# A change to a kernel

A Trainium2 kernel in Tile. Each change is traced through the code before it is run; then its result is given, and at the end why.

## The inputs

From the reference program:

~~~python
D_MODEL = 1024
BATCH = 1
SEQ = 1024
DEPTH = 1
CHUNK = 64
EPS = 1e-6
SSD_WIDTH = D_MODEL
SSD_HEAD_DIM = 64
SSD_HEADS = SSD_WIDTH // SSD_HEAD_DIM
SSD_GROUPS = 2
SSD_STATE = 128
SSD_CONV = 4
SSD_XBC = SSD_WIDTH + 2 * SSD_GROUPS * SSD_STATE
SC_WIDTH = D_MODEL
SC_GROUPS = 16
SC_CONV = 3
MIX_WIDTH = SSD_WIDTH + SC_WIDTH
IN_SIZES = (SSD_WIDTH, SSD_XBC, SSD_HEADS, SC_WIDTH, SC_WIDTH, SC_WIDTH)
IN_COLS = SSD_WIDTH + SSD_XBC + SSD_HEADS + 3 * SC_WIDTH
FFN_HIDDEN = 2816
FFN_CONV = 3
DT_MIN = 0.001
DT_MAX = 0.1
kernel_name = "hybrid_ssd_shortconv_adaln_block"
_first_inputs = setup_inputs
_narrow_inputs = setup_inputs
~~~

The reference program's inputs, by name, type and shape:

~~~text
x: float32 [1, 1024, 1024]
c: float32 [1, 1024]
w_ada: float32 [1, 1024, 6144]
b_ada: float32 [1, 6144]
norm1_w: float32 [1, 1024]
w_in: float32 [1, 1024, 5648]
ssd_conv_w: float32 [1, 4, 1536]
ssd_conv_b: float32 [1, 1536]
dt_bias: float32 [1, 16]
a_log: float32 [1, 16]
d_skip: float32 [1, 16]
ssd_norm_w: float32 [1, 1024]
sc_conv_w: float32 [1, 3, 1024]
sc_norm_w: float32 [1, 1024]
w_out: float32 [1, 2048, 1024]
norm2_w: float32 [1, 1024]
w_up: float32 [1, 1024, 5632]
ffn_conv_w: float32 [1, 3, 5632]
ffn_conv_b: float32 [1, 5632]
w_down: float32 [1, 2816, 1024]
final_norm_w: float32 [1024]
~~~

## The kernel

This version passes the check below.

~~~python
from contextlib import ExitStack
import numpy as np
import concourse.bass as bass
import concourse.tile as tile
from concourse import mybir
from concourse._compat import with_exitstack
F32 = mybir.dt.float32
F32R = mybir.dt.float32r
I32 = mybir.dt.int32
AF = mybir.ActivationFunctionType
ALU = mybir.AluOpType
P = 128
T = 1024
D = 1024
ND = D // P
NT = T // P
NH = 16
HD = 64
NF = 22
EPS = 1e-6
V_N1, V_CW, V_CB, V_SW, V_SN, V_YN, V_N2 = 0, 8, 56, 68, 92, 100, 108
V_FW, V_FB, V_C, V_BA = 116, 248, 292, 300
NV = 348
C_ID, C_CC, C_IN, C_SU, C_ON, C_SEL, C_SI = 0, 128, 256, 384, 512, 640, 642
NC = 658
@with_exitstack
def block_kernel(ctx: ExitStack, tc: tile.TileContext, x, crow, w_adat, w_gate, b_gate, w_m, w_z, w_dt,
                 w_out, w_up, w_down, vecs, rows, fnw, consts, out):
    nc = tc.nc
    PSUM = bass.MemoryType.PSUM
    left, right = "left", "right"
    pc = ctx.enter_context(tc.tile_pool(name="pc", bufs=1, side=left))
    ph = ctx.enter_context(tc.tile_pool(name="ph", bufs=16, side=left))
    pw = ctx.enter_context(tc.tile_pool(name="pw", bufs=4, side=left))
    pt = ctx.enter_context(tc.tile_pool(name="pt", bufs=4, side=left))
    pd = ctx.enter_context(tc.tile_pool(name="pd", bufs=1, space=bass.MemoryType.DRAM))
    pg = ctx.enter_context(tc.tile_pool(name="pg", bufs=2, space=PSUM))
    ps = ctx.enter_context(tc.tile_pool(name="ps", bufs=4, space=PSUM))
    uid = [0]
    def nm(s):
        uid[0] += 1
        return f"{s}{uid[0]}"
    def big():
        return pg.tile([P, T], F32, tag="pg", name=nm("pg"))
    def bank():
        return ps.tile([P, 512], F32, tag="ps", name=nm("ps"))
    def hpage():
        return ph.tile([P, T], F32R, tag="H", name=nm("H"))
    def tpage(dt=F32):
        return pt.tile([P, T], dt, tag="T", name=nm("T"))
    def rawpage():
        return pw.tile([P, 1024], F32, tag="raw", bufs=3, name=nm("raw"))
    vec = pc.tile([P, NV], F32, name="vec")
    nc.sync.dma_start(vec, vecs)
    cst = pc.tile([P, NC], F32, name="cst")
    rw = pc.tile([P, 3, NH], F32, name="rw")
    ident = cst[:, C_ID:C_ID + P]
    ones = cst[:, C_ON:C_ON + P]
    def col(i):
        return vec[:, i:i + 1]
    def rsqrt(src, n, inv):
        def t_():
            return pc.tile([P, n], F32, tag=f"rs{n}", bufs=3 if n > 16 else 8, name=nm("rs"))
        v, y, t = t_(), t_(), t_()
        nc.vector.tensor_scalar(v, src, inv, EPS, op0=ALU.mult, op1=ALU.add)
        nc.vector.tensor_scalar(y.bitcast(I32), v.bitcast(I32), -0.5, 0x5F3759DF,
                                op0=ALU.mult, op1=ALU.add)
        if n == 1:
            w = t_()
            nc.vector.tensor_scalar(w, v, -0.5, None, op0=ALU.mult)
        for _ in range(3):
            if n == 1:
                nc.vector.tensor_scalar(t, y, y, w, op0=ALU.mult, op1=ALU.mult)
                nc.vector.scalar_tensor_tensor(y, t, 1.5, y, op0=ALU.add, op1=ALU.mult)
            else:
                nc.vector.tensor_tensor(t, y, y, op=ALU.mult)
                nc.vector.scalar_tensor_tensor(t, t, -0.5, v, op0=ALU.mult, op1=ALU.mult)
                nc.vector.scalar_tensor_tensor(y, t, 1.5, y, op0=ALU.add, op1=ALU.mult)
        return y
    def split(hi, lo, src, scale=None):
        if scale is None:
            nc.scalar.activation(hi, src, AF.Copy)
            nc.vector.tensor_tensor(lo, src, hi.bitcast(F32), op=ALU.subtract)
        else:
            nc.scalar.activation(hi, src, AF.Copy, scale=scale)
            nc.vector.scalar_tensor_tensor(lo, src, scale, hi.bitcast(F32), op0=ALU.mult,
                                           op1=ALU.subtract)
    def mm3(o, ah, al, bh, bl, start, stop):
        nc.tensor.matmul(o, ah, bh, start=start, stop=False)
        nc.tensor.matmul(o, ah, bl, start=False, stop=False)
        nc.tensor.matmul(o, al, bh, start=False, stop=stop)
    def gemm_ct(w, hT, lT):
        o = big()
        wh = w[0].rearrange("p (k c) -> p k c", c=P)
        wl = w[1].rearrange("p (k c) -> p k c", c=P)
        for hf in range(2):
            s = slice(hf * 512, hf * 512 + 512)
            for k in range(ND):
                mm3(o[:, s], wh[:, k, :], wl[:, k, :], hT[k][:, s], lT[k][:, s],
                    k == 0, k == ND - 1)
        return o
    def load_w(src, fold=None, pool=None):
        raw = rawpage()
        nc.sync.dma_start(raw, src)
        if fold is not None:
            r2 = raw.rearrange("p (k c) -> p k c", c=512)
            nc.vector.tensor_tensor(r2, r2, fold.unsqueeze(1).to_broadcast([P, 2, 512]),
                                    op=ALU.mult)
        pool = pool or pw
        h = pool.tile([P, 1024], F32R, tag="wh", bufs=None if pool is pw else 2, name=nm("wh"))
        l = pool.tile([P, 1024], F32R, tag="wl", bufs=None if pool is pw else 2, name=nm("wl"))
        split(h, l, raw)
        return h, l
    cact = pc.tile([P, ND], F32, name="cact")
    nc.scalar.activation(cact, vec[:, V_C:V_C + ND], AF.Silu)
    def crow_in(t):
        nc.sync.dma_start(t, crow.partition_broadcast(P))
        nc.scalar.activation(t, t, AF.Silu)
        return t
    def mod_tile(name):
        return pc.tile([P, ND], F32, name=name)
    def mod_sum(t, sec, k, cr, raw=None):
        raw = rawpage() if raw is None else raw
        nc.sync.dma_start(raw, w_adat[sec * ND + k])
        nc.vector.scalar_tensor_tensor(raw, raw, 1.0, cr, op0=ALU.mult, op1=ALU.mult,
                                       accum_out=t[:, k:k + 1])
    def mod_shift(t, k, n, sec):
        b = V_BA + sec * ND + k
        nc.vector.tensor_tensor(t[:, k:k + n], t[:, k:k + n], vec[:, b:b + n], op=ALU.add)
    def mod_scale(t, k, n, sec, nv):
        mod_shift(t, k, n, sec)
        nc.vector.scalar_tensor_tensor(t[:, k:k + n], t[:, k:k + n], 1.0,
                                       vec[:, nv + k:nv + k + n], op0=ALU.add, op1=ALU.mult)
    def gate_init(acc, i):
        nc.gpsimd.memset(acc, 0.0)
        nc.sync.dma_start(acc[0:1, :], b_gate[i:i + 1, :])
    def gate_step(acc, i, k):
        raw = rawpage()
        nc.sync.dma_start(raw, w_gate[i, k])
        nc.vector.scalar_tensor_tensor(acc, raw, cact[:, k:k + 1], acc, op0=ALU.mult,
                                       op1=ALU.add)
    def gate_row(grow, acc):
        for hf in range(2):
            o = bank()
            nc.tensor.matmul(o, ones, acc[:, hf * 512:hf * 512 + 512], start=True, stop=True)
            nc.scalar.activation(grow[:, hf * 512:hf * 512 + 512], o, AF.Copy)
    px = tc.alloc_tile_pool(name="px", bufs=1, side=right)
    X = px.tile([P, NT, D], F32, name="X")
    a1 = tc.alloc_tile_pool(name="a1", bufs=1, side=right)
    ssq = pc.tile([P, NT], F32, name="ssq")
    A1c, sh1 = mod_tile("A1c"), mod_tile("sh1")
    cr = crow_in(tpage())
    b1p = mod_tile("b1p")
    nc.gpsimd.tensor_scalar(b1p, vec[:, V_BA + ND:V_BA + 2 * ND], 1.0, None, op0=ALU.add)
    def bcpage():
        return a1.tile([P, T], F32, tag="BC", bufs=4, name=nm("bc"))
    def mod1(k):
        mod_sum(A1c, 1, k, cr, bcpage())
        nc.vector.tensor_scalar(A1c[:, k:k + 1], A1c[:, k:k + 1], b1p[:, k:k + 1], col(V_N1 + k),
                                op0=ALU.add, op1=ALU.mult)
        mod_sum(sh1, 0, k, cr, bcpage())
        nc.gpsimd.tensor_tensor(sh1[:, k:k + 1], sh1[:, k:k + 1], col(V_BA + k), op=ALU.add)
    def xload(q):
        for c in range(q * 4, q * 4 + 4):
            nc.sync.dma_start(X[:, c, :], x[c * P:(c + 1) * P, :])
    def xnorm(q):
        for c in range(q * 4, q * 4 + 4):
            junk = a1.tile([P, D], F32, tag="seg", bufs=2, name=nm("junk"))
            nc.scalar.activation(junk, X[:, c, :], AF.Square, accum_out=ssq[:, c:c + 1])
        r = rsqrt(ssq[:, q * 4:q * 4 + 4], 4, 1.0 / D)
        for i in range(4):
            c = q * 4 + i
            if q == 0:
                nc.vector.tensor_scalar(X[:, c, :], X[:, c, :], r[:, i:i + 1], None, op0=ALU.mult)
            else:
                nc.scalar.activation(X[:, c, :], X[:, c, :], AF.Copy, scale=r[:, i:i + 1])
    xload(0)
    nc.sync.dma_start(cst, consts)
    mod1(0)
    xnorm(0)
    w8 = [load_w(w_m[8])]
    xload(1)
    xnorm(1)
    hT, lT = [hpage() for k in range(ND)], [hpage() for k in range(ND)]
    g8 = [big(), big()]
    def gpart(j, k, q):
        s = slice(q * 512, q * 512 + 512)
        ks = slice(k * P, (k + 1) * P)
        mm3(g8[j][:, s], w8[j][0][:, ks], w8[j][1][:, ks], hT[k][:, s], lT[k][:, s],
            k == 0, k == ND - 1)
    for k in range(ND):
        if k:
            mod1(k)
        xf = tpage()
        for q in range(2):
            s = slice(q * 512, q * 512 + 512)
            o = bank()
            for i in range(4):
                nc.tensor.transpose(o[:, i * P:(i + 1) * P],
                                    X[:, q * 4 + i, k * P:(k + 1) * P], ident)
            nc.scalar.activation(xf[:, s], o, AF.Identity, scale=A1c[:, k:k + 1],
                                 bias=sh1[:, k:k + 1])
            split(hT[k][:, s], lT[k][:, s], xf[:, s])
            gpart(0, k, q)
        if k == 0:
            w8.append(load_w(w_m[9]))
            nc.sync.dma_start(rw, rows.partition_broadcast(P))
            wdr = a1.tile([P, ND, NH], F32, tag="cb", bufs=2, name="wdr")
            nc.sync.dma_start(wdr, w_dt)
            wdt = a1.tile([P, ND, 2 * NH], F32R, tag="tp", bufs=1, name="wdt")
            split(wdt[:, :, 0:NH], wdt[:, :, NH:2 * NH], wdr)
    for k in range(ND):
        for q in range(2):
            gpart(1, k, q)
    odt = [bank(), bank()]
    for k in range(ND):
        for q in range(2):
            s = slice(q * 512, q * 512 + 512)
            nc.tensor.matmul(odt[q][:2 * NH, :], wdt[:, k, :], hT[k][:, s], start=k == 0,
                             stop=False)
            nc.tensor.matmul(odt[q][:2 * NH, :], wdt[:, k, :], lT[k][:, s], start=False,
                             stop=k == ND - 1)
    def gate1():
        acc = tpage()
        gate_init(acc, 0)
        for k in range(ND):
            gate_step(acc, 0, k)
            yield acc
    dts = a1.tile([2 * NH, T], F32, tag="seg", bufs=2, name="dts")
    for hf in range(2):
        nc.vector.tensor_copy(dts[:, hf * 512:hf * 512 + 512], odt[hf][:2 * NH, :])
    o = bank()
    for c in range(NT):
        nc.tensor.matmul(o[:, c * NH:(c + 1) * NH], dts[:, c * P:(c + 1) * P],
                         cst[:2 * NH, C_SI:C_SI + NH], start=True, stop=True)
    CH = NT * NH
    def sm(name):
        return pc.tile([P, CH], F32, name=name)
    def hb(a):
        return a.unsqueeze(1).to_broadcast([P, NT, NH])
    def v3(a):
        return a.rearrange("p (c h) -> p c h", h=NH)
    dt, ccv, Ein, Dec, Cd = sm("dt"), sm("ccv"), sm("Ein"), sm("Dec"), sm("Cd")
    aneg = pc.tile([P, NH], F32, name="aneg")
    tmp = tpage().rearrange("p (i c) -> p i c", c=CH)
    xr, e, u, s2, q, ac, ccT = [tmp[:, i, :] for i in range(7)]
    nc.vector.tensor_tensor(v3(xr), v3(o[:, 0:CH]), hb(rw[:, 0, :]), op=ALU.add)
    nc.scalar.activation(e, xr, AF.Abs)
    nc.scalar.activation(e, e, AF.Exp, scale=-1.0)
    nc.scalar.activation(aneg, rw[:, 1, :], AF.Exp)
    nc.vector.tensor_scalar(u, e, 2.0, None, op0=ALU.add)
    nc.vector.reciprocal(u, u)
    nc.vector.tensor_tensor(u, u, e, op=ALU.mult)
    nc.vector.tensor_tensor(s2, u, u, op=ALU.mult)
    nc.vector.tensor_scalar(q, s2, 1.0 / 15, 1.0 / 13, op0=ALU.mult, op1=ALU.add)
    for d in (11, 9, 7, 5, 3, 1):
        nc.vector.tensor_tensor(q, q, s2, op=ALU.mult)
        nc.vector.tensor_scalar(q, q, 1.0 / d, None, op0=ALU.add)
    nc.vector.tensor_tensor(q, q, u, op=ALU.mult)
    nc.vector.tensor_scalar(xr, xr, 0.0, None, op0=ALU.max)
    nc.vector.scalar_tensor_tensor(dt, q, 2.0, xr, op0=ALU.mult, op1=ALU.add)
    nc.vector.tensor_scalar(aneg, aneg, -1.0, None, op0=ALU.mult)
    nc.vector.tensor_tensor(v3(ac), v3(dt), hb(aneg), op=ALU.mult)
    o = bank()
    for i, cc in enumerate((C_CC, C_IN, C_SU, C_ON)):
        nc.tensor.matmul(o[:, i * P:(i + 1) * P], cst[:, cc:cc + P], ac, start=True, stop=True)
    nc.vector.tensor_copy(ccv, o[:, 0:P])
    for i, d in ((1, Ein), (2, Dec), (3, Cd)):
        nc.scalar.activation(d, o[:, i * P:(i + 1) * P], AF.Exp)
    o = bank()
    nc.tensor.transpose(o[:, 0:P], ccv, ident)
    nc.scalar.activation(ccT, o[:, 0:P], AF.Copy)
    ccd = pd.tile([CH * P], F32, name="ccd")
    nc.sync.dma_start(ccd.rearrange("(p t) -> p t", t=P), ccT)
    B = [None, None]
    Cm = [None, None]
    def to_time(t, j):
        for q in range(2):
            o = bank()
            for i in range(4):
                c = q * 4 + i
                nc.tensor.transpose(o[:, i * P:(i + 1) * P], t[:, c * P:(c + 1) * P], ident)
            nc.scalar.activation(X[:, q * 4:q * 4 + 4, j * P:(j + 1) * P],
                                 o.rearrange("p (c d) -> p c d", d=P), AF.Copy)
    late = []
    def flush():
        while late:
            late.pop(0)()
    for j in (8, 9, 10, 11, 0, 1, 2, 3, 4, 5, 6, 7):
        g = g8[j - 8] if j in (8, 9) else gemm_ct(load_w(w_m[j]), hT, lT)
        flush()
        if j < 8:
            t = tpage()
        else:
            t = bcpage()
            (B if j < 10 else Cm)[j % 2] = t
        w = [col(V_CW + i * 12 + j) for i in range(4)]
        nc.scalar.activation(t, g, AF.Identity, scale=w[3], bias=col(V_CB + j))
        for i in (1, 2, 3):
            nc.vector.scalar_tensor_tensor(t[:, i:], g[:, :T - i], w[3 - i], t[:, i:],
                                           op0=ALU.mult, op1=ALU.add)
        nc.scalar.activation(t, t, AF.Silu)
        if j < 8:
            late.append(lambda t=t, j=j: to_time(t, j))
    stat = pc.tile([P, NT, 16], F32, name="stat")
    yd = [pd.tile([P, T], F32, name=f"yd{j}") for j in range(8)]
    def shortconv(j):
        w = [col(V_SW + i * 8 + j) for i in range(3)]
        g = gemm_ct(load_w(w_m[20 + j]), hT, lT)
        flush()
        pr = tpage()
        nc.scalar.activation(pr, g, AF.Copy)
        g = gemm_ct(load_w(w_m[28 + j]), hT, lT)
        nc.vector.tensor_tensor(pr, g, pr, op=ALU.mult)
        ac = tpage()
        nc.scalar.activation(ac, pr, AF.Copy, scale=w[2])
        for i in (1, 2):
            nc.vector.scalar_tensor_tensor(ac[:, i:], pr[:, :T - i], w[2 - i], ac[:, i:],
                                           op0=ALU.mult, op1=ALU.add)
        g = gemm_ct(load_w(w_m[12 + j]), hT, lT)
        nc.vector.tensor_tensor(ac, g, ac, op=ALU.mult)
        nc.scalar.activation(pr, ac, AF.Square)
        nc.sync.dma_start(yd[j], ac)
        def stats():
            o = bank()
            for c in range(NT):
                nc.tensor.matmul(o[:, 2 * c:2 * c + 2], pr[:, c * P:(c + 1) * P],
                                 cst[:, C_SEL:C_SEL + 2], start=True, stop=True)
            nc.vector.tensor_copy(stat[:, :, 2 * j:2 * j + 2],
                                  o[:, 0:16].rearrange("p (c g) -> p c g", g=2))
        late.append(stats)
    state = [None, None]
    def ssd(c):
        for g in range(2):
            cs = slice(c * P, (c + 1) * P)
            gs = slice(g * 512, (g + 1) * 512)
            i0 = c * NH + g * 8
            seg = a1.tile([P, 8, P], F32, tag="seg", bufs=2, name=nm("seg"))
            nc.sync.dma_start(seg.rearrange("p h t -> p (h t)"),
                              ccd[i0 * P:(i0 + 8) * P].partition_broadcast(P))
            for h in range(8):
                cv = ccv[:, i0 + h:i0 + h + 1]
                nc.vector.tensor_scalar(seg[:, h, :], seg[:, h, :], cv, cv, op0=ALU.min,
                                        op1=ALU.subtract)
            nc.scalar.activation(seg, seg, AF.Exp)
            o = bank()
            nc.tensor.matmul(o[:, 0:P], B[g][:, cs], Cm[g][:, cs], start=True, stop=True)
            nc.tensor.transpose(o[:, P:2 * P], B[g][:, cs], ident)
            cb = a1.tile([P, P], F32, tag="cb", bufs=2, name=nm("cb"))
            nc.vector.tensor_tensor(cb, o[:, 0:P], cst[:, C_IN:C_IN + P], op=ALU.mult)
            bt = a1.tile([P, P], F32, tag="bt", bufs=2, name=nm("bt"))
            nc.scalar.activation(bt, o[:, P:2 * P], AF.Copy)
            nc.vector.tensor_tensor(seg, seg, cb.unsqueeze(1).to_broadcast([P, 8, P]),
                                    op=ALU.mult)
            def hv(a):
                return a.rearrange("p (h d) -> p h d", d=HD)
            def hc(a):
                return a[:, i0:i0 + 8].unsqueeze(2).to_broadcast([P, 8, HD])
            xd = a1.tile([P, 512], F32, tag="xd", bufs=1, name=nm("xd"))
            nc.vector.tensor_tensor(hv(xd), hv(X[:, c, gs]), hc(dt), op=ALU.mult)
            y = bank()
            for h in range(8):
                nc.tensor.matmul(y[:, h * HD:(h + 1) * HD], seg[:, h, :],
                                 xd[:, h * HD:(h + 1) * HD], start=True, stop=True)
            xg = X[:, c, gs]
            nc.gpsimd.tensor_tensor(hv(xg), hv(xg),
                                    rw[:, 2, g * 8:g * 8 + 8].unsqueeze(2).to_broadcast(
                                        [P, 8, HD]), op=ALU.mult)
            nc.vector.tensor_tensor(xg, y, xg, op=ALU.add)
            if c > 0:
                yo = bank()
                nc.tensor.matmul(yo, Cm[g][:, cs], state[g], start=True, stop=True)
                tp = a1.tile([P, 512], F32, tag="tp", bufs=1, name=nm("tp"))
                nc.vector.tensor_tensor(hv(tp), hv(yo), hc(Ein), op=ALU.mult)
                nc.vector.tensor_tensor(xg, xg, tp, op=ALU.add)
            if c < NT - 1:
                dx = a1.tile([P, 512], F32, tag="dx", bufs=1, name=nm("dx"))
                nc.vector.tensor_tensor(hv(dx), hv(xd), hc(Dec), op=ALU.mult)
                so = bank()
                nc.tensor.matmul(so, bt, dx, start=True, stop=True)
                ns = a1.tile([P, 512], F32, tag="st", bufs=3, name=nm("st"))
                if c == 0:
                    nc.scalar.activation(ns, so, AF.Copy)
                else:
                    nc.vector.tensor_tensor(hv(ns), hv(state[g]), hc(Cd), op=ALU.mult)
                    nc.vector.tensor_tensor(ns, so, ns, op=ALU.add)
                state[g] = ns
    flush()
    g1 = gate1()
    gacc = None
    for j in range(8):
        ssd(j)
        shortconv(j)
        for _ in range(2):
            gacc = next(g1, gacc) if j >= 4 else None
    a1.release()
    pxa = ctx.enter_context(tc.tile_pool(name="pxa", bufs=1, side=left, reuse_waits="tile"))
    xa = [pxa.tile([P, D], F32, name=f"xa{c}") for c in range(NT)]
    grow = pxa.tile([P, D], F32, name="grow")
    yss = pc.tile([P, 2 * NT], F32, name="yss")
    rd = pd.tile([16, T], F32, name="rd")
    A2c, sh2 = mod_tile("A2c"), mod_tile("sh2")
    def sc_stats():
        o = bank()
        nc.tensor.transpose(o[:, 0:P], rst, ident)
        rsT = pc.tile([P, P], F32, name="rsT")
        nc.scalar.activation(rsT, o[:, 0:P], AF.Copy)
        for c in range(NT):
            nc.sync.dma_start(rd[:, c * P:(c + 1) * P], rsT[c * 16:(c + 1) * 16, :])
    with tc.tile_pool(name="az", bufs=2, side=right, reuse_waits="tile") as az:
        for g in range(2):
            gs = slice(g * 512, (g + 1) * 512)
            wz = [load_w(w_z[g, i]) for i in range(4)]
            if g == 0:
                cr = crow_in(tpage())
            for tg in range(4):
                os_ = [bank(), bank()]
                for k in range(ND):
                    wh = wz[k // 2][0][:, (k % 2) * 512:(k % 2) * 512 + 512]
                    wl = wz[k // 2][1][:, (k % 2) * 512:(k % 2) * 512 + 512]
                    for i in range(2):
                        c = tg * 2 + i
                        cs = slice(c * P, (c + 1) * P)
                        mm3(os_[i], hT[k][:, cs], lT[k][:, cs], wh, wl, k == 0, k == ND - 1)
                for i in range(2):
                    c = tg * 2 + i
                    zt = az.tile([P, 512], F32, tag="zt", name=nm("zt"))
                    nc.scalar.activation(zt, os_[i], AF.Silu)
                    nc.vector.tensor_tensor(X[:, c, gs], X[:, c, gs], zt, op=ALU.mult)
                    nc.scalar.activation(zt, X[:, c, gs], AF.Square,
                                         accum_out=yss[:, g * NT + c:g * NT + c + 1])
                if g == 0 and tg == 0:
                    flush()
                    rst = rsqrt(stat.rearrange("p c g -> p (c g)"), P, 1.0 / 64)
                if g == 0 and tg == 2:
                    sc_stats()
                    gate_row(grow, gacc)
                mod_sum(A2c, 4, g * 4 + tg, cr)
                mod_sum(sh2, 3, g * 4 + tg, cr)
    mod_scale(A2c, 0, ND, 4, V_N2)
    mod_shift(sh2, 0, ND, 3)
    for c in range(NT):
        nc.sync.dma_start(xa[c], x[c * P:(c + 1) * P, :])
    h2, l2 = [None] * ND, [None] * ND
    b = tc.alloc_tile_pool(name="b", bufs=1, side=right, reuse_waits="tile")
    def sc_tile(j):
        yt, rt = tpage(), tpage()
        nc.sync.dma_start(yt, yd[j])
        for q in range(2):
            nc.sync.dma_start(rt[q * 64:(q + 1) * 64, :], rd[2 * j + q, :].partition_broadcast(64))
        nc.vector.scalar_tensor_tensor(yt, yt, col(V_SN + j), rt, op0=ALU.mult, op1=ALU.mult)
        h, l = hpage(), hpage()
        split(h, l, yt)
        return h, l
    def ssd_norm(g):
        r = rsqrt(yss[:, g * NT:(g + 1) * NT], NT, 1.0 / 512)
        for c in range(NT):
            v = X[:, c, g * 512:(g + 1) * 512]
            nc.vector.tensor_scalar(v, v, r[:, c:c + 1], None, op0=ALU.mult)
    def ssd_tile(j):
        h, l = (tpage(F32R), tpage(F32R)) if j >= 6 else (hpage(), hpage())
        for q in range(2):
            o = bank()
            for i in range(4):
                nc.tensor.transpose(o[:, i * P:(i + 1) * P],
                                    X[:, q * 4 + i, j * P:(j + 1) * P], ident)
            s = slice(q * 512, q * 512 + 512)
            split(h[:, s], l[:, s], o, scale=col(V_YN + j))
        return h, l
    gacc = b.tile([P, D], F32, name="gacc")
    def prep_y(kg):
        if kg >= 2:
            return [sc_tile(kg * 4 - 8 + i) for i in range(4)]
        return [ssd_tile(kg * 4 + i) for i in range(4)]
    def prep_w(kg, hf):
        return [load_w(w_out[kg, hf, i], fold=grow[:, hf * 512:hf * 512 + 512])
                for i in range(2)]
    def part(c, hf, ys, w):
        o = bank()
        for k in range(4):
            cs = slice(c * P, (c + 1) * P)
            ks = slice((k % 2) * 512, (k % 2) * 512 + 512)
            mm3(o, ys[k][0][:, cs], ys[k][1][:, cs], w[k // 2][0][:, ks], w[k // 2][1][:, ks],
                k == 0, k == 3)
        v = xa[c][:, hf * 512:hf * 512 + 512]
        nc.vector.tensor_tensor(v, o, v, op=ALU.add)
    order = (2, 3, 0, 1)
    ys = prep_y(2)
    ws = [prep_w(2, 0), prep_w(2, 1)]
    gate_init(gacc, 1)
    for n in range(3):
        for c in range(NT):
            part(c, 0, ys, ws[0])
            if n == 2:
                gate_step(gacc, 1, c)
        if n < 2:
            ssd_norm(n)
        y2 = prep_y(order[n + 1])
        w0 = prep_w(order[n + 1], 0)
        for c in range(NT):
            part(c, 1, ys, ws[1])
        ys, ws = y2, [w0, prep_w(order[n + 1], 1)]
    gate_row(grow, gacc)
    b.release()
    px.release()
    with tc.tile_pool(name="b2", bufs=1, side=right, reuse_waits="tile") as b:
        for k in range(ND):
            h2[k], l2[k] = hpage(), hpage()
        for q in range(2):
            xn = []
            for i in range(4):
                c = q * 4 + i
                if i % 2 == 0:
                    for hf in range(2):
                        part(c, hf, ys, ws[hf])
                        part(c + 1, hf, ys, ws[hf])
                t = b.tile([P, D], F32, tag="xn", bufs=4, name=nm("xn"))
                sq = pc.tile([P, 1], F32, tag="sq1", bufs=4, name=nm("sq1"))
                nc.scalar.activation(t, xa[c], AF.Square, accum_out=sq)
                r = rsqrt(sq, 1, 1.0 / D)
                nc.scalar.activation(t, xa[c], AF.Copy, scale=r)
                xn.append(t)
            for k in range(ND):
                o = bank()
                for i in range(4):
                    nc.tensor.transpose(o[:, i * P:(i + 1) * P],
                                        xn[i][:, k * P:(k + 1) * P], ident)
                s = slice(q * 512, q * 512 + 512)
                f = b.tile([P, 512], F32, tag="f", bufs=2, name=nm("f"))
                nc.scalar.activation(f, o, AF.Identity, scale=A2c[:, k:k + 1],
                                     bias=sh2[:, k:k + 1])
                split(h2[k][:, s], l2[k][:, s], f)
        wu = [load_w(w_up[i], pool=b) if i < 2 else None for i in range(2)]
    with tc.tile_pool(name="f", bufs=8, side=right, reuse_waits="tile") as pf:
        def conv(src, j):
            g = gemm_ct(wu[src] if src < 2 else load_w(w_up[src]), h2, l2)
            t = tpage()
            nc.scalar.activation(t, g, AF.Identity, scale=col(V_FW + 88 + j),
                                 bias=col(V_FB + j))
            for i in (1, 2):
                nc.vector.scalar_tensor_tensor(t[:, i:], g[:, :T - i],
                                               col(V_FW + (2 - i) * 44 + j), t[:, i:],
                                               op0=ALU.mult, op1=ALU.add)
            return t
        hid = [None] * NF
        def up(p):
            g = conv(2 * p, p)
            nc.scalar.activation(g, g, AF.Silu)
            v = conv(2 * p + 1, NF + p)
            nc.vector.tensor_tensor(v, g, v, op=ALU.mult)
            h = pf.tile([P, T], F32R, tag="FH", name=nm("fh"))
            l = pf.tile([P, T], F32R, tag="FH", name=nm("fl"))
            split(h, l, v)
            hid[p] = (h, l)
        def down_w(i, hf):
            return load_w(w_down[hf, i], fold=grow[:, hf * 512:hf * 512 + 512])
        def down_part(i0, n, c, hf, ws):
            o = bank()
            for k in range(2 * n):
                cs = slice(c * P, (c + 1) * P)
                ks = slice((k % 2) * 512, (k % 2) * 512 + 512)
                y = hid[2 * i0 + k]
                mm3(o, y[0][:, cs], y[1][:, cs], ws[k // 2][0][:, ks], ws[k // 2][1][:, ks],
                    k == 0, k == 2 * n - 1)
            v = xa[c][:, hf * 512:hf * 512 + 512]
            nc.vector.tensor_tensor(v, o, v, op=ALU.add)
        def down(i):
            for hf in range(2):
                w = [down_w(i, hf)]
                for c in range(NT):
                    down_part(i, 1, c, hf, w)
        for p in range(NF):
            up(p)
            if p >= 2 and p % 2 == 0 and p < NF - 2:
                down((p - 2) // 2)
        ws = [[down_w(NF // 2 - 2 + i, hf) for i in range(2)] for hf in range(2)]
        fw = rawpage()
        nc.sync.dma_start(fw, fnw.partition_broadcast(P))
        for c in range(NT):
            t = tpage()
            sq = pc.tile([P, 2], F32, tag="sq2", bufs=4, name=nm("sq2"))
            for hf in range(2):
                s = slice(hf * 512, hf * 512 + 512)
                down_part(NF // 2 - 2, 2, c, hf, ws[hf])
                nc.scalar.activation(t[:, s], xa[c][:, s], AF.Square, accum_out=sq[:, hf:hf + 1])
            nc.vector.tensor_tensor(sq[:, 0:1], sq[:, 0:1], sq[:, 1:2], op=ALU.add)
            r = rsqrt(sq[:, 0:1], 1, 1.0 / D)
            for hf in range(2):
                s = slice(hf * 512, hf * 512 + 512)
                nc.vector.scalar_tensor_tensor(t[:, s], xa[c][:, s], r, fw[:, s], op0=ALU.mult,
                                               op1=ALU.mult)
                nc.sync.dma_start(out[c * P:(c + 1) * P, s], t[:, s])
def _consts():
    i = np.arange(P)
    u, t = i[:, None], i[None, :]
    c = np.zeros((P, NC), np.float32)
    c[:, C_ID:C_ID + P] = u == t
    c[:, C_CC:C_CC + P] = ((u >= 64) & (u <= t)) * 1.0 - ((u < 64) & (u > t)) * 1.0
    c[:, C_IN:C_IN + P] = u <= t
    c[:, C_SU:C_SU + P] = u > t
    c[:, C_ON:C_ON + P] = 1.0
    c[:64, C_SEL] = 1.0
    c[64:, C_SEL + 1] = 1.0
    for k in range(2):
        c[k * 16:(k + 1) * 16, C_SI:C_SI + 16] = np.eye(16)
    return c
def _cols(a):
    return np.ascontiguousarray(a.reshape(-1, P).T)
def _stationary(w):
    k, n = w.shape
    return np.ascontiguousarray(
        w.reshape(k // P, P, n // P, P).transpose(2, 1, 0, 3).reshape(n // P, P, k))
def _moving(w):
    k, n = w.shape
    return np.ascontiguousarray(
        w.reshape(k // 256, 2, P, 2, 512).transpose(3, 0, 2, 1, 4).reshape(2, k // 256, P, 1024))
def kernel(**inputs):
    import concourse.bacc as _bacc
    import concourse.tile as _tile
    from concourse.bass_utils import run_bass_kernel_spmd as _run
    a = {k: np.asarray(v) for k, v in inputs.items()}
    w_in = a["w_in"][0]
    w_up = a["w_up"][0]
    NFH = w_up.shape[1] // 2
    up = _stationary(w_up)
    arrays = {
        "x": a["x"][0],
        "crow": a["c"][0],
        "w_adat": np.ascontiguousarray(a["w_ada"][0].T).reshape(6 * ND, P, D),
        "w_gate": a["w_ada"][0].reshape(ND, P, 6, D).transpose(2, 0, 1, 3)[2:6:3],
        "b_gate": a["b_ada"][0].reshape(6, D)[2:6:3],
        "w_m": _stationary(np.concatenate([w_in[:, 1024:2560], w_in[:, 2576:5648]], axis=1)),
        "w_z": _moving(w_in[:, 0:1024]),
        "w_dt": w_in[:, 2560:2576].reshape(ND, P, NH).transpose(1, 0, 2),
        "w_out": _moving(a["w_out"][0]).reshape(2, 4, 2, P, 1024).transpose(1, 0, 2, 3, 4),
        "w_up": np.stack([up[:NF], up[NF:]], axis=1).reshape(2 * NF, P, 1024),
        "w_down": _moving(a["w_down"][0]),
        "vecs": np.concatenate(
            [_cols(a[n]) for n in ("norm1_w", "ssd_conv_w", "ssd_conv_b", "sc_conv_w",
                                   "sc_norm_w", "ssd_norm_w", "norm2_w", "ffn_conv_w",
                                   "ffn_conv_b", "c", "b_ada")], axis=1),
        "rows": np.concatenate([a["dt_bias"], a["a_log"], a["d_skip"]], axis=0),
        "fnw": a["final_norm_w"],
        "consts": _consts(),
    }
    arrays = {k: np.ascontiguousarray(v) for k, v in arrays.items()}
    nc = _bacc.Bacc("TRN2", target_bir_lowering=False, num_devices=1)
    args = {
        k: nc.dram_tensor("in_" + k, v.shape, mybir.dt.from_np(v.dtype), kind="ExternalInput").ap()
        for k, v in arrays.items()
    }
    out = nc.dram_tensor("out_0", (T, D), F32, kind="ExternalOutput").ap()
    with _tile.TileContext(nc) as tc:
        block_kernel(tc, out=out, **args)
    r = _run(nc, [{"in_" + k: v for k, v in arrays.items()}], core_ids=[0])
    return np.asarray(r.results[0]["out_0"]).reshape(1, T, D)
~~~

## The check

Each version is built for the chip and then run in the instruction-level simulator with its race detector on. The run must end, and the outputs must be finite and agree with the reference within bounds. A version can fail by a data race, a semaphore race, a deadlock, NaN or inf, wrong values, a read of memory that it has not written, or a refusal by the build. The simulator fills memory that was never written with NaN and refuses most reads of bytes that still belong to an earlier tile. Tile gives a tile its slot at its first write; tiles of one tag take their slots in the order in which the code first writes them, while other ready work may be reordered; a deadlock over slots is found when the kernel is built.

## Change 1, to the kernel above

~~~diff
--- before.py
+++ after.py
@@ -21,10 +21,10 @@
 V_N1, V_CW, V_CB, V_SW, V_SN, V_YN, V_N2 = 0, 8, 56, 68, 92, 100, 108
 V_FW, V_FB, V_C, V_BA = 116, 248, 292, 300
 NV = 348
-C_ID, C_CC, C_IN, C_SU, C_ON, C_SEL, C_SI = 0, 128, 256, 384, 512, 640, 642
-NC = 658
+C_ID, C_CC, C_IN, C_SU, C_ON, C_SEL, C_SI = 0, 128, 256, 384, 512, 640, 672
+NC = 688
 @with_exitstack
-def block_kernel(ctx: ExitStack, tc: tile.TileContext, x, crow, w_adat, w_gate, b_gate, w_m, w_z, w_dt,
+def block_kernel(ctx: ExitStack, tc: tile.TileContext, x, crow, w_adat, w_m, w_z, w_dt,
                  w_out, w_up, w_down, vecs, rows, fnw, consts, out):
     nc = tc.nc
     PSUM = bass.MemoryType.PSUM
@@ -111,8 +111,6 @@
         l = pool.tile([P, 1024], F32R, tag="wl", bufs=None if pool is pw else 2, name=nm("wl"))
         split(h, l, raw)
         return h, l
-    cact = pc.tile([P, ND], F32, name="cact")
-    nc.scalar.activation(cact, vec[:, V_C:V_C + ND], AF.Silu)
     def crow_in(t):
         nc.sync.dma_start(t, crow.partition_broadcast(P))
         nc.scalar.activation(t, t, AF.Silu)
@@ -131,19 +129,15 @@
         mod_shift(t, k, n, sec)
         nc.vector.scalar_tensor_tensor(t[:, k:k + n], t[:, k:k + n], 1.0,
                                        vec[:, nv + k:nv + k + n], op0=ALU.add, op1=ALU.mult)
-    def gate_init(acc, i):
-        nc.gpsimd.memset(acc, 0.0)
-        nc.sync.dma_start(acc[0:1, :], b_gate[i:i + 1, :])
-    def gate_step(acc, i, k):
-        raw = rawpage()
-        nc.sync.dma_start(raw, w_gate[i, k])
-        nc.vector.scalar_tensor_tensor(acc, raw, cact[:, k:k + 1], acc, op0=ALU.mult,
-                                       op1=ALU.add)
-    def gate_row(grow, acc):
-        for hf in range(2):
-            o = bank()
-            nc.tensor.matmul(o, ones, acc[:, hf * 512:hf * 512 + 512], start=True, stop=True)
-            nc.scalar.activation(grow[:, hf * 512:hf * 512 + 512], o, AF.Copy)
+    def gate_out(t, sec):
+        mod_shift(t, 0, ND, sec)
+        o = bank()
+        nc.tensor.transpose(o[:ND, 0:P], t, ident)
+        gt = pc.tile([ND, P], F32, tag="gt", name=nm("gt"))
+        nc.scalar.activation(gt, o[:ND, 0:P], AF.Copy)
+        gd = pd.tile([D], F32, name=nm("gd"))
+        nc.sync.dma_start(gd.rearrange("(k p) -> k p", p=P), gt)
+        return gd
     px = tc.alloc_tile_pool(name="px", bufs=1, side=right)
     X = px.tile([P, NT, D], F32, name="X")
     a1 = tc.alloc_tile_pool(name="a1", bufs=1, side=right)
@@ -220,12 +214,6 @@
                              stop=False)
             nc.tensor.matmul(odt[q][:2 * NH, :], wdt[:, k, :], lT[k][:, s], start=False,
                              stop=k == ND - 1)
-    def gate1():
-        acc = tpage()
-        gate_init(acc, 0)
-        for k in range(ND):
-            gate_step(acc, 0, k)
-            yield acc
     dts = a1.tile([2 * NH, T], F32, tag="seg", bufs=2, name="dts")
     for hf in range(2):
         nc.vector.tensor_copy(dts[:, hf * 512:hf * 512 + 512], odt[hf][:2 * NH, :])
@@ -302,7 +290,9 @@
         nc.scalar.activation(t, t, AF.Silu)
         if j < 8:
             late.append(lambda t=t, j=j: to_time(t, j))
-    stat = pc.tile([P, NT, 16], F32, name="stat")
+    std = pd.tile([16, T], F32, name="std")
+    sel = pc.tile([P, 32], F32R, name="sel")
+    nc.vector.tensor_copy(sel, cst[:, C_SEL:C_SEL + 32])
     yd = [pd.tile([P, T], F32, name=f"yd{j}") for j in range(8)]
     def shortconv(j):
         w = [col(V_SW + i * 8 + j) for i in range(3)]
@@ -322,12 +312,22 @@
         nc.scalar.activation(pr, ac, AF.Square)
         nc.sync.dma_start(yd[j], ac)
         def stats():
-            o = bank()
-            for c in range(NT):
-                nc.tensor.matmul(o[:, 2 * c:2 * c + 2], pr[:, c * P:(c + 1) * P],
-                                 cst[:, C_SEL:C_SEL + 2], start=True, stop=True)
-            nc.vector.tensor_copy(stat[:, :, 2 * j:2 * j + 2],
-                                  o[:, 0:16].rearrange("p (c g) -> p c g", g=2))
+            for q in range(2):
+                s = slice(q * 512, q * 512 + 512)
+                if j < 7:
+                    sqh = a1.tile([P, 512], F32R, tag="tp", bufs=1, name=nm("sqh"))
+                    sql = a1.tile([P, 512], F32R, tag="dx", bufs=1, name=nm("sql"))
+                    sv = a1.tile([P, 512], F32, tag="xd", bufs=1, name=nm("sv"))[:2, :]
+                else:
+                    pg_ = tpage(F32R)
+                    sqh, sql = pg_[:, 0:512], pg_[:, 512:]
+                    sv = tpage()[:2, 0:512]
+                split(sqh, sql, pr[:, s])
+                o = bank()
+                nc.tensor.matmul(o[:32, :], sel, sqh, start=True, stop=False)
+                nc.tensor.matmul(o[:32, :], sel, sql, start=False, stop=True)
+                nc.scalar.activation(sv, o[:2, :], AF.Copy)
+                nc.sync.dma_start(std[2 * j:2 * j + 2, s], sv)
         late.append(stats)
     state = [None, None]
     def ssd(c):
@@ -386,33 +386,33 @@
                     nc.vector.tensor_tensor(ns, so, ns, op=ALU.add)
                 state[g] = ns
     flush()
-    g1 = gate1()
-    gacc = None
+    g1, g2 = mod_tile("g1"), mod_tile("g2")
     for j in range(8):
         ssd(j)
+        if j == 4:
+            cr = crow_in(tpage())
+        if j >= 4:
+            mod_sum(g1, 2, 2 * j - 8, cr)
+            mod_sum(g1, 2, 2 * j - 7, cr)
         shortconv(j)
-        for _ in range(2):
-            gacc = next(g1, gacc) if j >= 4 else None
     a1.release()
     pxa = ctx.enter_context(tc.tile_pool(name="pxa", bufs=1, side=left, reuse_waits="tile"))
     xa = [pxa.tile([P, D], F32, name=f"xa{c}") for c in range(NT)]
     grow = pxa.tile([P, D], F32, name="grow")
+    def load_grow(gd):
+        nc.sync.dma_start(grow, gd.partition_broadcast(P))
     yss = pc.tile([P, 2 * NT], F32, name="yss")
     rd = pd.tile([16, T], F32, name="rd")
     A2c, sh2 = mod_tile("A2c"), mod_tile("sh2")
     def sc_stats():
-        o = bank()
-        nc.tensor.transpose(o[:, 0:P], rst, ident)
-        rsT = pc.tile([P, P], F32, name="rsT")
-        nc.scalar.activation(rsT, o[:, 0:P], AF.Copy)
-        for c in range(NT):
-            nc.sync.dma_start(rd[:, c * P:(c + 1) * P], rsT[c * 16:(c + 1) * 16, :])
+        st = pc.tile([P, P], F32, name="scst")
+        nc.sync.dma_start(st, std.rearrange("g (c t) -> (g c) t", t=P))
+        r = rsqrt(st, P, 1.0 / 64)
+        nc.sync.dma_start(rd.rearrange("g (c t) -> (g c) t", t=P), r)
     with tc.tile_pool(name="az", bufs=2, side=right, reuse_waits="tile") as az:
         for g in range(2):
             gs = slice(g * 512, (g + 1) * 512)
             wz = [load_w(w_z[g, i]) for i in range(4)]
-            if g == 0:
-                cr = crow_in(tpage())
             for tg in range(4):
                 os_ = [bank(), bank()]
                 for k in range(ND):
@@ -431,12 +431,14 @@
                                          accum_out=yss[:, g * NT + c:g * NT + c + 1])
                 if g == 0 and tg == 0:
                     flush()
-                    rst = rsqrt(stat.rearrange("p c g -> p (c g)"), P, 1.0 / 64)
+                    gd1 = gate_out(g1, 2)
+                    load_grow(gd1)
                 if g == 0 and tg == 2:
                     sc_stats()
-                    gate_row(grow, gacc)
                 mod_sum(A2c, 4, g * 4 + tg, cr)
                 mod_sum(sh2, 3, g * 4 + tg, cr)
+                mod_sum(g2, 5, g * 4 + tg, cr)
+    gd2 = gate_out(g2, 5)
     mod_scale(A2c, 0, ND, 4, V_N2)
     mod_shift(sh2, 0, ND, 3)
     for c in range(NT):
@@ -467,7 +469,6 @@
             s = slice(q * 512, q * 512 + 512)
             split(h[:, s], l[:, s], o, scale=col(V_YN + j))
         return h, l
-    gacc = b.tile([P, D], F32, name="gacc")
     def prep_y(kg):
         if kg >= 2:
             return [sc_tile(kg * 4 - 8 + i) for i in range(4)]
@@ -487,12 +488,9 @@
     order = (2, 3, 0, 1)
     ys = prep_y(2)
     ws = [prep_w(2, 0), prep_w(2, 1)]
-    gate_init(gacc, 1)
     for n in range(3):
         for c in range(NT):
             part(c, 0, ys, ws[0])
-            if n == 2:
-                gate_step(gacc, 1, c)
         if n < 2:
             ssd_norm(n)
         y2 = prep_y(order[n + 1])
@@ -500,7 +498,7 @@
         for c in range(NT):
             part(c, 1, ys, ws[1])
         ys, ws = y2, [w0, prep_w(order[n + 1], 1)]
-    gate_row(grow, gacc)
+    load_grow(gd2)
     b.release()
     px.release()
     with tc.tile_pool(name="b2", bufs=1, side=right, reuse_waits="tile") as b:
@@ -576,20 +574,25 @@
         ws = [[down_w(NF // 2 - 2 + i, hf) for i in range(2)] for hf in range(2)]
         fw = rawpage()
         nc.sync.dma_start(fw, fnw.partition_broadcast(P))
-        for c in range(NT):
+        def finish(c):
             t = tpage()
             sq = pc.tile([P, 2], F32, tag="sq2", bufs=4, name=nm("sq2"))
             for hf in range(2):
                 s = slice(hf * 512, hf * 512 + 512)
-                down_part(NF // 2 - 2, 2, c, hf, ws[hf])
                 nc.scalar.activation(t[:, s], xa[c][:, s], AF.Square, accum_out=sq[:, hf:hf + 1])
+                nc.vector.tensor_tensor(xa[c][:, s], xa[c][:, s], fw[:, s], op=ALU.mult)
             nc.vector.tensor_tensor(sq[:, 0:1], sq[:, 0:1], sq[:, 1:2], op=ALU.add)
             r = rsqrt(sq[:, 0:1], 1, 1.0 / D)
+            nc.scalar.activation(t[:, 0:512], xa[c][:, 0:512], AF.Copy, scale=r)
+            nc.sync.dma_start(out[c * P:(c + 1) * P, 0:512], t[:, 0:512])
+            nc.vector.tensor_scalar(t[:, 512:], xa[c][:, 512:], r, None, op0=ALU.mult)
+            nc.sync.dma_start(out[c * P:(c + 1) * P, 512:], t[:, 512:])
+        for c in range(NT):
             for hf in range(2):
-                s = slice(hf * 512, hf * 512 + 512)
-                nc.vector.scalar_tensor_tensor(t[:, s], xa[c][:, s], r, fw[:, s], op0=ALU.mult,
-                                               op1=ALU.mult)
-                nc.sync.dma_start(out[c * P:(c + 1) * P, s], t[:, s])
+                down_part(NF // 2 - 2, 2, c, hf, ws[hf])
+            if c:
+                finish(c - 1)
+        finish(NT - 1)
 def _consts():
     i = np.arange(P)
     u, t = i[:, None], i[None, :]
@@ -627,8 +630,6 @@
         "x": a["x"][0],
         "crow": a["c"][0],
         "w_adat": np.ascontiguousarray(a["w_ada"][0].T).reshape(6 * ND, P, D),
-        "w_gate": a["w_ada"][0].reshape(ND, P, 6, D).transpose(2, 0, 1, 3)[2:6:3],
-        "b_gate": a["b_ada"][0].reshape(6, D)[2:6:3],
         "w_m": _stationary(np.concatenate([w_in[:, 1024:2560], w_in[:, 2576:5648]], axis=1)),
         "w_z": _moving(w_in[:, 0:1024]),
         "w_dt": w_in[:, 2560:2576].reshape(ND, P, NH).transpose(1, 0, 2),
~~~

### Trace

**Step 1. Hunks in order.**
- Constants: `C_SI` moves from 642 to 672, `NC` from 658 to 688; the `w_gate` and `b_gate` parameters go.
- `cact` removed.
- `gate_init`, `gate_step`, `gate_row` are replaced by `gate_out`: one PSUM bank, `pc` tag `gt`, DRAM tile `gd`.
- `gate1` generator removed.
- `stat` is replaced by DRAM `std` and F32R `sel` [128, 32].
- `stats` rewritten: a1 tags `tp`, `dx`, `xd` for j < 7, two `T` pages for j = 7.
- Main loop: `g1`, `g2`; `cr` loaded at j = 4; two `mod_sum` calls per trip from j = 4.
- `load_grow` added; `sc_stats` goes through DRAM; the old `cr` load goes.
- az loop: `gate_out(g1, 2)`, `load_grow(gd1)`, `mod_sum(g2, ...)`; `gd2` after it.
- Pool `b` loses `gacc`; `load_grow(gd2)` stands where `gate_row` stood.
- Final norm moves to `finish`, one trip behind.
- Host arrays for the removed arguments go.

**Step 2. Constants.** `sel` copies `cst[:, 640:672]`. `_consts` starts from `np.zeros`, sets column 640 for rows below 64 and 641 for the rest, and puts the 16-wide `C_SI` block at 672 to 687, inside 688. Columns 642 to 671 are zero, so all 32 stationary columns are defined. The dt matmul reads `C_SI:C_SI + NH`, the same new position.

**Step 3. Does `stats` touch a1 after its release?** `shortconv(j)` queues `stats`; `flush()` in `shortconv(j + 1)` runs it. So j = 0 runs in `shortconv(1)` and j = 6 in `shortconv(7)`, before `a1.release()`. Stats 7 is flushed at g = 0, tg = 0, after the release, and takes the `else` branch. The captured `j` is the parameter of each `shortconv` call. The line `if j < 7` settles it.

**Step 4. Slots with `bufs=1`.** Trip q = 0 writes `sqh` (tp), `sql` (dx), then `sv` (xd). The two matmuls end the first two; the DMA to `std` ends `sv`. Trip q = 1 needs only those ends. Before it, `ssd(j+1)` has written `xd`, `tp`, `dx`, whose last readers are its own instructions, none of which depends on `stats`. The next `ssd` waits only for these finished uses. No cycle. At 2048 bytes each, the new tiles match the tags' sizes.

**Step 5. `T` slots, four.** At j = 4, `cr` takes one; `pr_3` is held until the flush before `pr_4` is written. Thereafter `cr`, `pr`, `ac` make three. At stats 7: `pr_7`, `cr`, `pg_`, `sv` make four, once `ac_7` has been stored to `yd[7]`. For q = 1, `pg_` waits for the q = 0 matmuls and `sv` for its store; neither needs a later tile. `cr` lives to the last `mod_sum`, before `sc_tile` asks for pages. The removed `gacc` page pays for the longer life.

**Step 6. Values and legality of the statistic.** `split` writes both F32R halves. The matmul is [128, 32] by [128, 512] into `o[:32, :]`, 512 fp32 and one bank. `start=True` on the first and not on the second is the accumulation rule the Trainium skill's PSUM page states. ScalarE reads PSUM rows 0 and 1 and writes SBUF; DMA touches only SBUF and DRAM. Row 2j is the sum over partitions 0 to 63, row 2j + 1 the rest.

**Step 7. Who writes `std` before its read?** Eight calls times two halves fill [16, 1024]. The last is issued at tg = 0 and `sc_stats` comes at tg = 2. Could the load overtake the stores on one queue? Queue order would not prevent it, but `std` is a pool tile and Tile places waits on its recorded accesses. The view `"g (c t) -> (g c) t"` has a uniform stride of 128, giving [128, 128]. `rsqrt` keeps elements in place and `rd` uses the same view, so `rd[2 * j + q, :]` is the row `sc_tile` expects. `rs128` has three buffers for `v, y, t`.

**Step 8. Gates.** For j = 4 to 7, columns 2j − 8 and 2j − 7 cover 0,1 through 6,7. `g2` covers g*4 + tg = 0 to 7. Sections 2 and 5 are what `[2:6:3]` selected; `mod_shift` adds bias columns `V_BA + sec*8`. Transposing [128, 8] gives `o[:8, 0:128]`; `gd[k*128 + p] = t[p, k]`, the natural feature order, broadcast to `grow`. `gt` has one buffer, and the first use ends at its DMA long before the second.

**Step 9. `grow` overwritten too early?** The first load precedes `prep_w(2, 0)`. `load_grow(gd2)` follows `prep_w(order[n + 1], 1)` at n = 2, the last output-projection fold; the tracked write-after-read edge holds the DMA until that fold has read. `down_w` then reads the MLP gate. `xa` and `grow` may lie on former a1 bytes; Tile's release dependencies cover that, and nothing later writes a1.

**Step 10. Space.** With 32-byte padding `pc` holds: vec 1408, cst 2752, rw 192, ssq 32, three mod tiles 96, rs4 256, rs8 256, rs1 256, rs128 1536, five small maps 2560, aneg 64, sel 128, g1 and g2 64, gt 512, yss 64, A2c and sh2 64, scst 512, sq1 128, sq2 128: 11008 bytes. Left: 11008 + 65536 + 45056 + 16384 = 137984. With px 32768 and a1 38912: 209664. az phase: 137984 + 36864 + 32768 + 4096 = 211712. b2 phase: 137984 + 36864 + 36864 = 211712. Against 208 KiB = 212992, 1280 bytes remain. PSUM stays 4 + 4 banks.

**Step 11. Empty pool.** `b` now has no tile between allocation and `b.release()`. No printed line makes that invalid; the builder's handling is not shown.

**Step 12. `finish`.** `Square` reads each half of `xa[c]` before the in-place multiply by `fw`; Tile orders the pair across ScalarE and VectorE. The two halves' sums are added, so the norm uses unweighted values, and output is `xa*fw*r`. `t` is overwritten only after the squares, and both halves are stored. Trips c = 1 to 7 finish 0 to 6; `finish(NT - 1)` does 7. `down_part` for c touches another tile. Per call, `rs1` needs four of eight buffers.

**Step 13. Weighing.** No fault was found. The riskiest new access is stats 7 after a1 is gone, closed by `if j < 7` with its `T` pages; next is the `std` round trip, closed by tracked DRAM tiles. Residual doubt is the 1280-byte margin and the empty pool. The forecast is a pass.

Verdict before the run: it passes the check (chance of passing: 88 in 100).

### Result

The version passed the check.

## Why change 1 passed

A near version was refused by the build:

~~~text
ValueError: Not enough space for pool "a1" with 42 kb per partition, max_allocated=0 in MemoryType.SB. There was 37.09375 kb per partition left
  Pool allocated at kernel.py:143
  line 654, in kernel: block_kernel(tc, out=out, **args)
~~~

From that version to this one:

~~~diff
--- before.py
+++ after.py
@@ -316,14 +316,15 @@
                 s = slice(q * 512, q * 512 + 512)
                 if j < 7:
-                    sqh = a1.tile([P, 512], F32R, tag="sqh", name=nm("sqh"))
-                    sql = a1.tile([P, 512], F32R, tag="sql", name=nm("sql"))
+                    sqh = a1.tile([P, 512], F32R, tag="tp", bufs=1, name=nm("sqh"))
+                    sql = a1.tile([P, 512], F32R, tag="dx", bufs=1, name=nm("sql"))
+                    sv = a1.tile([P, 512], F32, tag="xd", bufs=1, name=nm("sv"))[:2, :]
                 else:
                     pg_ = tpage(F32R)
                     sqh, sql = pg_[:, 0:512], pg_[:, 512:]
+                    sv = tpage()[:2, 0:512]
                 split(sqh, sql, pr[:, s])
                 o = bank()
                 nc.tensor.matmul(o[:32, :], sel, sqh, start=True, stop=False)
                 nc.tensor.matmul(o[:32, :], sel, sql, start=False, stop=True)
-                sv = pc.tile([2, 512], F32, tag="sv", bufs=2, name=nm("sv"))
                 nc.scalar.activation(sv, o[:2, :], AF.Copy)
                 nc.sync.dma_start(std[2 * j:2 * j + 2, s], sv)
~~~

The easiest place to break was SBUF space for the new `stats` scratch. By recount, a1's tags `BC`, `seg`, `cb`, `tp`, `bt`, `xd`, `dx` and `st` take 38912 bytes, 38 KiB. The near version added tags `sqh` and `sql`, 2048 bytes each, giving the 42 kb of the message. It also kept `sv` in `pc` with `bufs=2`, 4096 bytes, leaving 37.09375 kb.

This version writes `tag="tp"`, `tag="dx"` and `tag="xd"` with `bufs=1`. The rule, that tiles of one tag share slots sized to the largest, makes the three scratch tiles free: a1 is 38 KiB again, and without `sv` in `pc` 41.09375 kb is left. Either move alone would still fail: 38 against 37.09375, or 42 against 41.09375 (not run).

Sharing is safe because each `stats` tile's last reader, a matmul or the store to `std`, needs no later tile of these tags. `if j < 7` sends the last call, flushed after `a1.release()`, to `T` pages, where `cr`, `pr` and the two scratch pages make exactly four.

On a chip. No chip run of this version is shown, and a pass in the simulator leaves that open.

The trace in hindsight. The forecast was right. Steps 3, 4, 5 and 10 decided it: a1 reuse, the `T` count and the byte sum. One number in step 10 fails: "1280 bytes remain". The near message leaves 37984 bytes where the trace's own sum (170752, plus 4096 for `sv`, out of 212992) gives 38144. So 160 more bytes are unavailable, their source not printed, and 1120 remain. The sum of 11008 for `pc` agrees with the printed tiles. Step 4 also says that `ssd(j+1)` has written `dx`; for j = 6 it has not, since `ssd(7)` skips `dx` under `if c < NT - 1`. The slot's earlier user is then `ssd(6)` or an earlier `stats` call, so the conclusion stands. Step 11 rested on unseen builder behaviour for the empty pool `b`; the result shows the build accepts it. The pass also settles the tight phases.

To carry over. When a change adds scratch tiles to a nearly full SBUF, add up every pool alive at each allocation: a new tag costs its full size for the pool's life, while reusing a tag costs no space if the new tile is no larger than the tag's slots, and is safe if the old tile's readers can finish first.
